# A change to a kernel

A Trainium2 kernel in Tile. Each change is traced through the code before it is run; then its result is given, and at the end why.

## The inputs

From the reference program:

~~~python
D_MODEL = 1024
BATCH = 1
SEQ = 512
DEPTH = 2
HEAD_DIM = 64
GRID_W = 64
BLOCK = 128
NA_HEADS = 8
NA_ROW_K = 8
NA_COL_K = 16
SW_Q_HEADS = 8
SW_KV_HEADS = 2
SW_WINDOW = 128
DIFF_HEADS = 4
N_BRANCH = 3
BRANCH_W = 512
D_FF = 2816
ROPE_THETA = 10000.0
EPS = 1e-6
NEG = -1e30
A_W = NA_HEADS * HEAD_DIM
B_QW = SW_Q_HEADS * HEAD_DIM
B_KVW = SW_KV_HEADS * HEAD_DIM
C_QKW = 2 * DIFF_HEADS * HEAD_DIM
C_VW = DIFF_HEADS * 2 * HEAD_DIM
SPLIT_SIZES = (A_W, A_W, A_W, B_QW, B_KVW, B_KVW, C_QKW, C_QKW, C_VW, N_BRANCH * D_MODEL)
IN_COLS = sum(SPLIT_SIZES)
kernel_name = "hybrid_natten_swa_diffattn_macaron_encoder"
_drawn_inputs = setup_inputs
def setup_inputs(seed: int = 0) -> dict:
    key = jax.random.key(seed)
    ks = jax.random.split(key, 24)
    L, D, F = DEPTH, D_MODEL, D_FF
    def nrm(k, shape, scale):
        return jax.random.normal(k, shape, jnp.float32) * scale
    def gain(k, n):
        return 1.0 + nrm(k, (L, n), 0.05)
    return {
        "x": nrm(ks[0], (BATCH, SEQ, D), 1.0),
        "ffn1_pre_g": gain(ks[1], D),
        "ffn1_w_gu": nrm(ks[2], (L, D, 2 * F), D ** -0.5),
        "ffn1_w_down": nrm(ks[3], (L, F, D), F ** -0.5),
        "ffn1_post_g": gain(ks[4], D),
        "mix_pre_g": gain(ks[5], D),
        "w_in": nrm(ks[6], (L, D, IN_COLS), D ** -0.5),
        "na_rpb": nrm(ks[7], (L, NA_HEADS, 2 * NA_ROW_K - 1, 2 * NA_COL_K - 1), 0.5),
        "sw_sink": nrm(ks[8], (L, SW_Q_HEADS), 1.0),
        "diff_lambda_q1": nrm(ks[9], (L, HEAD_DIM), 0.1),
        "diff_lambda_k1": nrm(ks[10], (L, HEAD_DIM), 0.1),
        "diff_lambda_q2": nrm(ks[11], (L, HEAD_DIM), 0.1),
        "diff_lambda_k2": nrm(ks[12], (L, HEAD_DIM), 0.1),
        "diff_subln_g": gain(ks[13], 2 * HEAD_DIM),
        "w_branch": nrm(ks[14], (L, N_BRANCH, BRANCH_W, D), BRANCH_W ** -0.5),
        "b_gate": nrm(ks[15], (L, N_BRANCH, D), 0.1),
        "w_out": nrm(ks[16], (L, D, D), D ** -0.5),
        "mix_post_g": gain(ks[17], D),
        "ffn2_pre_g": gain(ks[18], D),
        "ffn2_w_gu": nrm(ks[19], (L, D, 2 * F), D ** -0.5),
        "ffn2_w_down": nrm(ks[20], (L, F, D), F ** -0.5),
        "ffn2_post_g": gain(ks[21], D),
    }
def setup_inputs(seed=0):
    import zlib
    import numpy as np
    out = dict(_drawn_inputs(seed))
    spreads = {}
    factors = {'sw_sink': 8.0, 'diff_lambda_q1': 2.938, 'ffn2_post_g': 2.669}
    for name, (base, spread) in spreads.items():
        noise = np.random.default_rng([zlib.crc32(name.encode()), seed]).standard_normal(out[name].shape)
        drawn = base * np.exp(spread * noise) if base else spread * noise
        out[name] = __import__('jax').numpy.asarray(drawn.astype(out[name].dtype))
    for name, factor in factors.items():
        out[name] = (out[name] * factor).astype(out[name].dtype)
    return out
~~~

## The kernel

This version passes the check below. Parts that the changes do not touch are left out, as marked.

~~~python
import math
from contextlib import ExitStack
import numpy as np
import concourse.bass as bass
import concourse.tile as tile
from concourse import mybir
from concourse._compat import with_exitstack
F32 = mybir.dt.float32
F32R = mybir.dt.float32r
AF = mybir.ActivationFunctionType
ALU = mybir.AluOpType
AX = mybir.AxisListType
P = 128
L = 2
D = 1024
KD = D // P
T = 512
NT = T // P
FF = 2816
KF = FF // P
HALVES = (slice(0, T // 2), slice(T // 2, T))
WHOLE = slice(0, T)
EPS = 1e-6
NEG = -1e30
WB = 8
AHEAD = 2
# ... lines 27 to 29 left out
KS = 8
KP = KF - 2 * KS
# ... lines 32 to 35 left out
QA, KA, VA, QB, KB, VB, QC, KC, VC, GL = 0, 4, 8, 12, 16, 17, 18, 22, 26, 30
# ... lines 37 to 58 left out
ORDER = """
# ... lines 60 to 74 left out
    at = 1024
# ... lines 76 to 85 left out
    at = 0
# ... lines 87 to 94 left out
def encoder_kernel(ctx: ExitStack, tc: tile.TileContext, order, xT, wts, cols, rows, rpb, consts, tables, out):
    nc = tc.nc
    PSUM = bass.MemoryType.PSUM
    cp = ctx.enter_context(tc.tile_pool(name="cp", bufs=1))
    sb = ctx.enter_context(tc.tile_pool(name="sb", bufs=1))
    ps = ctx.enter_context(tc.tile_pool(name="ps", bufs=1, space=PSUM))
    dr = ctx.enter_context(tc.tile_pool(name="dr", bufs=1, space=bass.MemoryType.DRAM))
    phase = [None]
    BUFS = {"X": 6, "n": 2, "wr": 3, "wp": 4}
    ABUFS = {"f": {"t": 4, "x": 10}, "m": {"t": 5, "h": 4, "rr": 2, "tx": 5, "st": 16, "g": 10, "s": 2, "pt": 4}}
    PBUFS = {"mm": 4, "at": 3, "o": 1}
    def open_phase(kind):
        pool = ExitStack()
        phase[0] = (kind, pool.enter_context(tc.tile_pool(name=nm("ph"), bufs=1, reuse_waits="tile")))
# ... lines 109 to 111 left out
    def nm(s):
        serial[0] += 1
        return f"{s}{serial[0]}"
    def big(tag, dt=F32, shape=(P, T), name="v"):
        if tag in BUFS:
            return sb.tile(list(shape), dt, tag=tag, name=nm(name), bufs=BUFS[tag])
        kind, pool = phase[0]
        return pool.tile(list(shape), dt, tag=tag, name=nm(name), bufs=ABUFS[kind][tag])
    def small(tag, w=4, bufs=4):
        return sb.tile([P, w], F32, tag=tag, name=nm(tag), bufs=bufs)
    def bank(tag):
        return ps.tile([P, T], F32, tag=tag, name=nm(tag), bufs=PBUFS[tag])
    V, A, G, PE = nc.vector, nc.scalar, nc.gpsimd, nc.tensor
    def f(t):
        return t.bitcast(F32)
# ... lines 127 to 130 left out
    epst = cp.tile([P, 1], F32, tag="eps", name="eps")
# ... lines 132 to 136 left out
    ident = cons[:, 384:512]
# ... lines 138 to 140 left out
    HB = WB // 2
    stream = {"raw": [], "ready": [], "made": 0, "held": {}, "limit": 0, "stop": NTILES * 2, "later": [], "pace": 1, "eng": nc.scalar, "beside": []}
    def wpart(name, dt=F32R):
        t = sb.tile([P, 2, HB, P], dt, tag="wp", name=nm(name), bufs=BUFS["wp"])
        return t[:, 0], t[:, 1]
    def holder(tag):
        return lambda: [big(tag, F32R, (P, HB, P), name="w") for _ in range(2)]
    def fetch(parts, eng=None):
        raw = sb.tile([P, WB, P], F32, tag="wr", name=nm("wr"), bufs=BUFS["wr"])
        src = wts[len(stream["raw"])].rearrange("p (a b) -> p a b", b=P)
        for c in range(0, WB, WB // parts):
            cs = slice(c, c + WB // parts)
            (eng or stream["eng"]).dma_start(raw[:, cs, :], src[:, cs, :])
        stream["raw"].append(raw)
    def ensure(n):
        while stream["made"] < min(n, stream["stop"]):
# ... lines 157 to 159 left out
            raw = stream["raw"][i // 2][:, i % 2 * HB : i % 2 * HB + HB, :]
# ... lines 161 to 168 left out
    def step():
        n = len(order)
        if n % HB == 0:
            upto = n // HB + 1 + AHEAD
            if n // HB < stream["limit"]:
                upto = min(upto, stream["limit"])
# ... lines 175 to 189 left out
    extra, down, sums = [], {}, {}
    def quarter(k, u):
        return KP + KS * (int(k[1]) - 1) + 2 * u, HB * (int(k[0]) - 1)
    for l in range(L):
        for which in (1, 2):
            name = f"ffn{which}_w_down"
            places = {(k, u): quarter(k, u) for k in ("11", "12", "21", "22") for u in range(KS // 2)}
            places.update({(f"n{n + 1}", u): (2 * u, HB * n) for n in range(2) for u in range(KP // 2)})
            for key, (r, c) in places.items():
                src = wts[(NSTREAM + len(extra)) // WB].rearrange("p (a b) -> p a b", a=2)
                extra.extend((name, l, r + i, c + n) for i in range(2) for n in range(HB))
# ... lines 201 to 214 stand in the diff
        mark = G.tensor_copy(small("mark", 1, 2), src)
        with tc.issue_after(mark.ins):
            for call in calls:
                call()
    G.memset(ones, 1.0)
    G.memset(epst, EPS)
    nc.scalar.dma_start(colt, cols)
    A.activation(dummy, ones[:, 0:1], AF.Copy)
    kept = []
    def first_loads(hT):
        def load(hs, *bs):
            for b in bs:
                nc.sync.dma_start(hT[:, b, hs], xT[b * P : (b + 1) * P, hs])
# ... lines 228 to 237 left out
        for _ in range(WARM):
            PE.matmul(warm[:, :P], ones, ones, start=True, stop=True)
        V.tensor_scalar(out=half, in0=colt, scalar1=0.5, scalar2=None, op0=ALU.mult)
    def mm3(acc, w, x, start, stop):
        if len(x[0].shape) == 3:
            acc = acc.rearrange("p (a b) -> p a b", a=2)
        PE.matmul(acc, w[0], x[0], start=start, stop=False)
        PE.matmul(acc, w[0], x[1], start=False, stop=False)
        PE.matmul(acc, w[1], x[0], start=False, stop=stop)
    def dense(blocks, X, tags=("mm",), i=None, accs=None, ws=None, midway=None, hooks={}):
        accs = accs or [bank(tags[n % len(tags)]) for n in range(len(blocks))]
        kept = []
# ... lines 250 to 260 left out
    def dense1(name, l, c, X, r0=0, tag="mm", midway=None):
        return dense([(name, l, r0, c)], X, (tag,), midway=midway)[0]
    def split(src, tag="a", scale=None, shape=(P, T)):
        hi = big(tag, F32R, shape, name="hi")
        lo = big(tag, F32R, shape, name="lo")
        if scale is None:
            A.activation(hi, src, AF.Copy)
            V.tensor_tensor(out=lo, in0=src, in1=f(hi), op=ALU.subtract)
        else:
            A.activation(hi, src, AF.Copy, scale=scale)
            V.scalar_tensor_tensor(out=lo, in0=src, scalar=scale, in1=f(hi), op0=ALU.mult, op1=ALU.subtract)
        return hi, lo
# ... lines 273 to 284 left out
        V.tensor_scalar(out=ms[:, :nt], in0=tot[:, :nt], scalar1=1.0 / n, scalar2=EPS, op0=ALU.mult, op1=ALU.add)
        A.activation(r[:, :nt], ms[:, :nt], AF.Sqrt)
        V.reciprocal(out=r[:, :nt], in_=r[:, :nt])
        return spread(r, nt)
    class Squares:
        def __init__(self):
            self.acc, self.seen = None, []
        def add(self, eng, src, cs):
            if cs not in self.seen and WHOLE not in self.seen:
                if self.acc is None:
                    self.acc = big("t", name="ss")
                self.seen.append(cs)
                A.activation(self.acc[:, cs], src, AF.Square)
                return
            sq = big("t", name="sq")
            A.activation(sq[:, cs], src, AF.Square)
# ... lines 301 to 313 stand in the diff
        dense(first, X, (), 1, accs, ws)
        return accs
    def firsts_of(l, phase):
        if phase == 1:
            return [("w_in", l, 0, c) for c in (QA, KA, VA)]
        gu = f"ffn{1 if phase == 0 else 2}_w_gu"
        return [(gu, l, 0, 0), (gu, l, 0, KF), (gu, l, 0, 1)]
    def ordered():
        return tc.manual_schedule(engines={PE.engine, A.engine, V.engine})
    class Operand:
        def __init__(self, raw):
            form = (P, 2, KD // 2, T // 2)
            def tiles(tag, dt, name):
                return [sb.tile(list(form), dt, tag=tag, name=nm(name), bufs=BUFS[tag]) for _ in range(2)]
            self.hi, self.lo = [], []
            for _ in range(2):
                for part in (self.hi, self.lo):
                    part.append(sb.tile(list(form), F32R, tag="X", name=nm("X"), bufs=BUFS["X"]))
            self.raw = tiles("n", F32, "n") if raw else None
# ... lines 333 to 340 stand in the diff
            for n, x in enumerate(factors):
                if x != 1.0:
# ... lines 343 to 349 stand in the diff
        def gain(self, halves, name, l):
            at = l * ROWW + ROWS + GAINS.index(name) * D
# ... lines 352 to 414 stand in the diff
        for l in range(L):
            lam_init = 0.8 - 0.6 * math.exp(-0.3 * l)
            e = small("lam", 2, 2)
            for i in range(2):
                pr = small("lampr", 64, 1)
                V.tensor_tensor(out=pr, in0=rowt[:, l, 128 * i : 128 * i + 64], in1=rowt[:, l, 128 * i + 64 : 128 * i + 128], op=ALU.mult)
                V.tensor_reduce(out=e[:, i : i + 1], in_=pr, axis=AX.X, op=ALU.add)
# ... lines 422 to 429 left out
    def ffn(l, which, X, accs):
        gu, dn = f"ffn{which}_w_gu", f"ffn{which}_w_down"
        HK, HT = KD // 2, T // 2
        pool = phase[0][1]
        first = X is None
        plain = 6 if first else 4
        def z(tag, dt=F32R, shape=(P, 2, T)):
            return pool.tile(list(shape), dt, tag=tag, name=nm(tag), bufs=1)
        def spare(tag):
            def take():
                t = z(tag, shape=(P, 2, HB, P))
                return t[:, 0], t[:, 1]
            return take
# ... lines 443 to 445 left out
        between = None
        if first:
            hT = z("a1", F32, (P, KD, T))
            first_loads(hT)
            X = Operand(False)
            def operand(i):
                for b in range(KD):
                    src = hT[:, b, HALVES[i]]
                    p, q = (t[:, i, :] for t in X.blocks[b])
                    A.activation(p, src, AF.Copy, scale=gcol(b))
                    V.scalar_tensor_tensor(out=q, in0=src, scalar=gcol(b), in1=f(p), op0=ALU.mult, op1=ALU.subtract)
            operand(0)
            rowt = z("lt4", F32).rearrange("p a b -> p (a b)")[:, : L * ROWS].rearrange("p (a b) -> p a b", a=L)
            nc.sync.dma_start(rowt, rows.rearrange("(a b) -> a b", a=L)[:, :ROWS].partition_broadcast(P))
# ... lines 460 to 467 stand in the diff
        def place(m):
            if m < KP:
                if m == 0:
                    few.append(z("ap", F32, (P, KP, T)))
                acts[m] = few[0][:, m, :]
            elif m < KP + KS:
                if m == KP:
                    low2[0] = z("a1", F32, (P, 2, KS, HT))
                    low2[1] = []
                acts[m] = low2[0][:, :, m - KP, :]
            else:
                k = m - KP - KS
                if k % HK == 0:
                    low2[1].append(sb.tile([P, 2, HK, HT], F32, tag="n", name=nm("a2"), bufs=BUFS["n"]))
                acts[m] = low2[1][k // HK][:, :, k % HK, :]
# ... lines 483 to 490 stand in the diff
                    t = sb.tile([P, 2, T], F32R, tag="wp", name=nm("part"), bufs=BUFS["wp"])
                    parts.append([t[:, 0, :], t[:, 1, :]])
                else:
                    parts.append([big("t", F32R, name="part") for _ in range(2)])
            for k in range(2):
                p, q, a = PH[u][k], PL[u][k], few[0][:, 2 * u + k, :]
                A.activation(p, a, AF.Copy)
                V.tensor_tensor(out=q, in0=a, in1=f(p), op=ALU.subtract)
# ... lines 499 to 511 left out
        hi, lo, raw = {}, {}, {}
# ... lines 513 to 526 left out
        raws, W = {}, {}
# ... lines 528 to 536 left out
        def sum13(g):
            W[g]["r13"] = sb.tile([P, 2, HB, P], F32, tag="wp", name=nm("r13"), bufs=BUFS["wp"])
            base = raws[g][1][:, 1].unsqueeze(1).to_broadcast([P, 2, HK, P])
# ... lines 540 to 584 left out
        if first:
# ... lines 586 to 593 left out
            own = [sb.tile([P, 2, HK, HT], F32R, tag="X", name=nm("X"), bufs=BUFS["X"]) for _ in range(2)]
# ... lines 595 to 600 left out
            def keep(tb):
                d = dr.tile([P, D], F32, tag="kept", name=nm("kept"), bufs=2 * NT)
                for i in range(2):
                    tp = bank("o")
                    for k in range(HB):
                        PE.transpose(tp[:, k * P : (k + 1) * P], hT[:, HB * i + k, tb * P : (tb + 1) * P], ident)
                    t = big("t", name="h")
                    A.activation(t, tp, AF.Copy)
                    nc.sync.dma_start(d[:, i * T : (i + 1) * T], t)
                kept.append(d)
# ... lines 611 to 632 left out
            )
        )
        if not first:
            u1 = dense1(gu, l, KF + 1, X.blocks, tag="at")
        finish(0, g0, u0)
# ... lines 638 to 644 stand in the diff
            divide("21", X.hi[1][:, 1], X.lo[1][:, 1])
        sum2(0)
        low13(0)
        high12(0)
        low12(0)
# ... lines 650 to 661 left out
        def product(acc, w, x, start, stop):
            for k in range(HK):
                ws, xs = (w[0][:, k, :], w[1][:, k, :]), (hi[x][:, k, :], lo[x][:, k, :])
                for n, (i, j) in enumerate(((0, 0), (0, 1), (1, 0))):
                    PE.matmul(
                        acc, ws[i], xs[j], start=start and k == n == 0, stop=stop and k == HK - 1 and n == 2,
                        skip_group_check=True,
                    )
# ... lines 670 to 712 left out
        def gated(g):
            m = plain + g
            t, v = groups[g]["t"], groups[g]["v"]
            if m >= KP:
                t, v = two(t), two(v)
            V.tensor_tensor(out=place(m), in0=t, in1=v, op=ALU.mult)
        UNITS, LAST = KS // 2, KP // 2
# ... lines 720 to 738 stand in the diff
                V.scalar_tensor_tensor(out=q, in0=src, scalar=-1.0, in1=f(h), op0=ALU.mult, op1=ALU.subtract)
# ... lines 740 to 753 stand in the diff
            ks = slice(HK * c, HK * c + HK)
            if k == "t":
                return tau[c]
            j = int(k[1]) - 1
            return low2[0][:, j, ks, :] if k[0] == "1" else low2[1][c][:, j]
        def cut(k, src, c):
            if c == 0:
                forms[k] = [sb.tile([P, KS, HT], F32R, tag="X", name=nm("f" + k), bufs=BUFS["X"]) for _ in range(2)]
            ks = slice(HK * c, HK * c + HK)
# ... lines 763 to 779 left out
        for g in range(count):
            more, last = g + 1 < count, g + 1 == count
# ... lines 782 to 821 left out
            if more:
                low12(g + 1)
                sum4(g + 1)
                fetches(g + 2)
                p5(g)
                high24(g + 1)
            if g == count - 3:
# ... lines 829 to 841 stand in the diff
        t3(1)
        a, c, e, d = [], [], [], []
        b = seeds
        kept_v = {}
        def tok(t, k, tb):
# ... lines 847 to 850 left out
        def seven(s, accs, start, stop, tbs=(0, 1)):
            kind, u = seq[s]
            w = wsplit[s]
            for k in range(2):
                for tb in tbs:
                    x = tuple(tok(t, 2 * u + k, tb) for t in forms[kind])
                    unit(
                        accs[tb], x, (w[0][:, k, :], w[1][:, k, :]), start and u == k == 0,
                        stop and u == UNITS - 1 and k == 1,
                    )
        def straight(s, lows, highs, fresh, ends):
            kind, u = seq[s]
            w = wsplit[s]
            for k in range(2):
                for tb in (2, 3, 0, 1):
                    x = tuple(t[u][k][:, tb * P : (tb + 1) * P] for t in (PH, PL))
                    acc = lows[tb] if tb < 2 else highs[tb - 2]
                    unit(
                        acc, x, (w[0][:, k, :], w[1][:, k, :]), fresh and tb > 1 and u == k == 0,
                        ends and tb > 1 and u == LAST - 1 and k == 1,
                    )
        def plus(name, accs):
            for i in range(2):
# ... lines 874 to 885 stand in the diff
            hN = z("a1", F32, (P, NT, 2, T))
            gains = [halves(z("ht1", F32))] + ([halves(z("lt1", F32))] if following else [])
            def value(tb, n):
                return kept_v[("v1", "v2")[n] + ("1", "2")[tb // 2]][:, tb % 2, :]
# ... lines 890 to 908 stand in the diff
        jobs = {}
        def job(kind, u, *calls):
            jobs.setdefault(base[kind] + u, []).extend(calls)
        job("1", 3, at(settle, 0))
        job("7", 0, seed_b, at(settle, 1))
        job("7", 3, at(settle, 2))
        job("7", 1, at(both, ndiff, "t", "t", "11"))
        job("7", 2, at(both, cut, "6", "t"))
        job("n2", 0, at(copies, "v22", "ht4", c))
        job("n2", 1, at(both, ndiff, "t", "t", "21"))
        job("n2", 2, at(both, cut, "4", "t"))
        job("6", 0, at(plus, "v22", d))
        job("6", 1, at(both, diff, "12", "11", "12"))
        job("6", 2, at(both, cut, "2", "21"))
        job("4", 0, at(copies, "v21", "lt4", a))
        job("4", 1, at(both, cut, "5", "12"))
# ... lines 925 to 940 stand in the diff
            if kind == "1":
                seven(s, a, True, False)
            elif kind == "7":
                forms["7"] = forms["3"]
                seven(s, c, True, False)
            elif kind == "n2":
# ... lines 947 to 951 left out
            elif kind == "4":
                seven(s, c, False, True)
            elif kind == "n1":
                if u == 0:
                    e.extend((bank("at"), bank("o")))
                straight(s, b, e, True, False)
            elif kind == "2":
                seven(s, b, False, True)
# ... lines 960 to 992 stand in the diff
        return hand[0].X, accs
    def perm(ap):
        return ap.rearrange("p (r j c) -> p j r c", r=8, j=4)
    def natural(ap):
        return ap.rearrange("p (j r c) -> p j r c", r=8, j=4)
    def stacks(x, both):
        hi, lo = split(x, "tx")
# ... lines 1000 to 1012 left out
    def turn(x, heads):
        tp = bank("at")
        for b in range(NT):
            PE.transpose(tp[:, b * P : (b + 1) * P], x[:, b * P : (b + 1) * P], ident)
        if heads == 2:
            v = [big("st", F32R, (P, 2, 2, P), name="v") for _ in range(2)]
            for g in range(2):
                src = tp[:, g * 256 : g * 256 + 256].rearrange("p (b h d) -> p b h d", b=2, h=2)
                vv = v[g].rearrange("p b h (e d) -> p b h e d", e=2)
                A.activation(vv[:, :, :, 0, :], src, AF.Copy)
                V.tensor_tensor(out=vv[:, :, :, 1, :], in0=src, in1=f(v[g]).rearrange("p b h (e d) -> p b h e d", e=2)[:, :, :, 0, :], op=ALU.subtract)
            return lambda j, s: v[j // 2][:, j % 2, s, :]
        return split(tp, "st")
    def softmax_pv(sq, sk, vof, bias, scale, sink, odst, oview):
        ss, nmx = [], small("nmx")
        sall, at = big("s", shape=(P, NT * T), name="s"), 0
        for i in range(NT):
# ... lines 1030 to 1037 left out
            V.tensor_tensor_reduce(
                out=s, in0=sp, in1=bias(i), scale=-1.0, scalar=3e38, op0=ALU.add, op1=ALU.min,
                accum_out=nmx[:, i : i + 1],
# ... lines 1041 to 1051 left out
        V.reciprocal(out=l, in_=l)
# ... lines 1053 to 1055 left out
        for j in range(NT):
            i0, i1 = window(j)
            n = (i1 - i0) * P
            tp = bank("at")[:, :n]
# ... lines 1060 to 1068 left out
        V.tensor_tensor(out=odst, in0=oview(op[0:64, :]), in1=oview(t), op=ALU.add)
    def rope(acc, cosR, sinR):
        raw = big("tx", name="raw")
        A.activation(raw, acc, AF.Copy)
        sh = big("tx", name="sh")
        for q in range(4):
            o = q ^ 1
            nc.sync.dma_start(sh[32 * q : 32 * q + 32], raw[32 * o : 32 * o + 32])
        x = big("tx", name="x")
        V.tensor_tensor(out=x, in0=acc, in1=cosR, op=ALU.mult)
        G.tensor_tensor(out=sh, in0=sh, in1=sinR, op=ALU.mult)
        V.tensor_tensor(out=x, in0=x, in1=sh, op=ALU.add)
# ... lines 1081 to 1088 stand in the diff
        masks = {}
        for dst, c0 in ((cosR, 0), (sinR, 512)):
            nc.sync.dma_start(dst, tables[:, c0 : c0 + T])
        for c0, n in ((0, 512), (512, 384)):
            m = big("g", name="mask")
# ... lines 1094 to 1096 left out
        def biases(hd):
            raw = big("g", name="braw")
# ... lines 1099 to 1114 left out
        def plain(acc, p, scale=1.0):
            x = big("tx", name="x")
            A.activation(natural(x) if p else x, perm(acc) if p else acc, AF.Copy, scale=scale)
            return x
# ... lines 1119 to 1122 left out
        oa = [sb.tile([P, 4, T], F32R, tag="X", name=nm("oa"), bufs=BUFS["X"]) for _ in range(2)]
# ... lines 1124 to 1229 left out
        held = {}
        def do(u):
            kind, i = u[:2], int(u[2:] or 0)
            if kind == "qa":
                if i == 0:
                    held[u] = qkv_a(*first)
                else:
                    early = second if i == 1 else []
                    late = [dense1(w, l, c + i, X) for c in (QA, KA, VA)[len(early) :]]
# ... lines 1239 to 1247 left out
            elif kind == "ab":
                attn_b(i, held.pop(f"qb{i}"), *held["kb"])
            elif kind == "ac":
                attn_c(*held.pop(f"qc{i}"))
            elif kind == "fc":
                finish_c(i)
            elif kind[0] == "g":
# ... lines 1255 to 1283 stand in the diff
        for k in range(KD):
            wq = wquad("w_out", l, k, 0)
            for tb in range(NT):
# ... lines 1287 to 1312 stand in the diff
            X, accs = ffn(l, 1, X, accs)
        with open_phase("m"):
            X, accs = mixer(l, X, accs)
        with open_phase("f"):
            X, accs = ffn(l, 2, X, accs)
    assert len(order) == NSTREAM, (len(order), NSTREAM)
    order.extend(extra)
    assert len(order) == NBLOCKS
def build(order):
# ... lines 1322 to 1332 left out
    args = [nc.dram_tensor(f"in_{n}_dram", s, F32, kind="ExternalInput").ap() for n, s in shapes.items()]
    args.append(nc.dram_tensor("out_0_dram", (D, T), F32, kind="ExternalOutput").ap())
# ... lines 1335 to 1363 left out
    order = []
# ... lines 1365 to 1367 left out
~~~

## The check

Each version is built for the chip and then run in the instruction-level simulator with its race detector on. The run must end, and the outputs must be finite and agree with the reference within bounds. A version can fail by a data race, a semaphore race, a deadlock, NaN or inf, wrong values, a read of memory that it has not written, or a refusal by the build. The simulator fills memory that was never written with NaN and refuses most reads of bytes that still belong to an earlier tile. Tile gives a tile its slot at its first write; tiles of one tag take their slots in the order in which the code first writes them, while other ready work may be reordered; a deadlock over slots is found when the kernel is built.

## Change 1, to the kernel above

~~~diff
--- before.py
+++ after.py
@@ -201,14 +201,14 @@
                 down[l, which, key] = src
     def sum_up(l, which):
         steps = []
-        def begin_sum(key, old, u):
-            t = dr.tile([P, 2, T], F32, tag="sum", name=nm("sum"), bufs=L * 2 * 4 * (KS // 2))
-            G.dma_start(t, down[l, which, (old, u)] if old == "21" else sums[l, which, (old, u)])
+        def begin_sum(key, u):
+            t = dr.tile([P, 2, T], F32, tag="sum", name=nm("sum"), bufs=L * 2 * 2 * (KS // 2))
+            G.dma_start(t, down[l, which, ("21", u)])
             sums[l, which, (key, u)] = t
         def add_to(key, more, u):
             G.dma_start(sums[l, which, (key, u)], down[l, which, (more, u)], accum_op=ALU.add, max_dma_last_dim=4096)
-        for key, old, more in (("s3", "21", "11"), ("s2", "s3", "22"), ("s1", "21", "22"), ("s4", "s2", "12")):
-            steps.extend((lambda key=key, old=old, u=u: begin_sum(key, old, u)) for u in range(KS // 2))
+        for key, more in (("s3", "11"), ("s1", "22")):
+            steps.extend((lambda key=key, u=u: begin_sum(key, u)) for u in range(KS // 2))
             steps.extend((lambda key=key, more=more, u=u: add_to(key, more, u)) for u in range(KS // 2))
         return steps
     def paced(calls, src):
@@ -301,13 +301,14 @@
             eng.tensor_tensor(out=self.acc[:, cs], in0=self.acc[:, cs], in1=sq[:, cs], op=ALU.add)
     def finish_rms(s, rB):
         V.tensor_copy(rB, inv_rms(s.acc, D, NT))
-    def begin(X, first, spare, tags, hooks=(), between=None):
+    def announce(first, spare):
         assert len(order) % HB == 0
         at = len(order) // HB
         stream["limit"] = at + len(first) * KD // HB
         held = range(at + BUFS["wp"], stream["limit"])
         stream["held"] = dict(zip(held, spare))
         assert len(held) <= len(spare)
+    def begin(X, first, tags, hooks=(), between=None):
         accs, ws = dense(first, X, tags, 0, hooks=dict(hooks))
         if between:
             between()
@@ -333,8 +334,8 @@
             h = KD // 2
             self.blocks = [(self.hi[k // h][:, :, k % h, :], self.lo[k // h][:, :, k % h, :]) for k in range(KD)]
     class Handover:
-        def __init__(self, l, post, factors, following, gains, hold, value, raw, tags):
-            self.tags = tags
+        def __init__(self, l, post, factors, following, gains, hold, value, raw, banks):
+            self.banks = banks
             self.following, self.value, self.X, self.raw = following, value, None, raw
             self.hold = hold
             self.g1 = self.gain(gains[0], post, l)
@@ -343,7 +344,7 @@
                     V.tensor_scalar(out=self.g1[n], in0=self.g1[n], scalar1=x, scalar2=None, op0=ALU.mult)
             if following:
                 self.g2 = self.gain(gains[1], *following)
-            self.ss = [small("sh", 2, 8) for _ in range(NT)]
+            self.sums = {}
             for tb in range(NT):
                 for n in range(2):
                     nc.sync.dma_start(hold(tb, n), kept[tb][:, n * T : (n + 1) * T])
@@ -352,63 +353,87 @@
             for n in range(2):
                 nc.sync.dma_start(halves[n], rows[at + n * T : at + (n + 1) * T].partition_broadcast(P))
             return halves
-        def take(self, tb, n, src):
+        def square(self, key, src):
             junk = big("t", name="junk")
-            A.activation(junk, src, AF.Square, accum_out=self.ss[tb][:, n : n + 1])
+            s = self.sums[key] = small("sh", 1, 24)
+            A.activation(junk, src, AF.Square, accum_out=s)
+        def part(self, key):
+            s = self.sums[key]
+            V.tensor_scalar(out=s, in0=s, scalar1=1.0 / D, scalar2=EPS, op0=ALU.mult, op1=ALU.add)
+        def root(self, early, late):
+            s = self.sums[late]
+            A.activation(s, s, AF.Sqrt, scale=1.0 / D, bias=self.sums[early])
+        def over(self, key):
+            s = self.sums[key]
+            V.reciprocal(out=s, in_=s)
+        def gained(self, tb, n, src):
             V.tensor_tensor(out=self.value(tb, n), in0=src, in1=self.g1[n], op=ALU.mult)
-        def rms(self, ss):
-            r = small("rh", 1, 8)
-            V.tensor_tensor(out=r, in0=ss[:, 0:1], in1=ss[:, 1:2], op=ALU.add)
-            A.activation(r, r, AF.Sqrt, scale=1.0 / D, bias=epst)
-            V.reciprocal(out=r, in_=r)
-            return r
-        def merge(self, tb):
-            r = self.rms(self.ss[tb])
-            s2 = small("sh", 2, 8)
+        def early(self, tb, n, src):
+            self.square(("y", tb, n), src)
+            self.gained(tb, n, src)
+            self.part(("y", tb, n))
+        def add(self, tb, n, r):
+            h = self.hold(tb, n)
+            V.scalar_tensor_tensor(out=h, in0=self.value(tb, n), scalar=self.sums[r], in1=h, op0=ALU.mult, op1=ALU.add)
+            if self.following:
+                self.square(("h", tb, n), h)
+        def keep(self, tb):
+            if self.following:
+                d = dr.tile([P, D], F32, tag="kept", name=nm("kept"), bufs=2 * NT)
+                for n in range(2):
+                    nc.sync.dma_start(d[:, n * T : (n + 1) * T], self.hold(tb, n))
+                kept[tb] = d
+        def norm(self, tb, n):
+            r = self.sums["h", tb, 1]
+            V.scalar_tensor_tensor(
+                out=self.value(tb, n), in0=self.hold(tb, n), scalar=r, in1=self.g2[n], op0=ALU.mult, op1=ALU.mult
+            )
+        def late(self, tb, n, src, *between):
+            between = list(between)
+            def more():
+                if between:
+                    between.pop(0)()
+            self.square(("y", tb, n), src)
+            self.root(("y", tb, 1 - n), ("y", tb, n))
+            self.gained(tb, n, src)
+            more()
+            self.over(("y", tb, n))
+            self.add(tb, 0, ("y", tb, n))
+            self.add(tb, 1, ("y", tb, n))
+            if self.following:
+                self.part(("h", tb, 0))
+                self.root(("h", tb, 0), ("h", tb, 1))
+                more()
+                self.over(("h", tb, 1))
+                for i in range(2):
+                    self.norm(tb, i)
+            self.keep(tb)
+        def turn(self, tb):
+            src = self.value if self.following else self.hold
             for n in range(2):
-                y, h = self.value(tb, n), self.hold(tb, n)
-                V.scalar_tensor_tensor(out=h, in0=y, scalar=r, in1=h, op0=ALU.mult, op1=ALU.add)
-                if self.following:
-                    junk = big("t", name="junk")
-                    A.activation(junk, h, AF.Square, accum_out=s2[:, n : n + 1])
-            if not self.following:
-                for n in range(2):
-                    tp = bank(self.tags[n])
-                    for k in range(HB):
-                        PE.transpose(tp[:, k * P : (k + 1) * P], self.hold(tb, n)[:, k * P : (k + 1) * P], ident)
-                    o = self.value(tb, n)
-                    (A.activation(o, tp, AF.Copy) if n else V.tensor_copy(o, tp))
-                    nc.sync.dma_start(
-                        out[n * T : (n + 1) * T, tb * P : (tb + 1) * P].rearrange("(k p) t -> p k t", p=P),
-                        o.rearrange("p (k t) -> p k t", k=HB),
-                    )
-                return
-            d = dr.tile([P, D], F32, tag="kept", name=nm("kept"), bufs=2 * NT)
-            for n in range(2):
-                nc.sync.dma_start(d[:, n * T : (n + 1) * T], self.hold(tb, n))
-            kept[tb] = d
-            r = self.rms(s2)
-            for n in range(2):
-                x = self.value(tb, n)
-                V.scalar_tensor_tensor(out=x, in0=self.hold(tb, n), scalar=r, in1=self.g2[n], op0=ALU.mult, op1=ALU.mult)
-        def turn(self, tb):
+                for k in range(HB):
+                    PE.transpose(self.banks[tb][n][:, k * P : (k + 1) * P], src(tb, n)[:, k * P : (k + 1) * P], ident)
+        def operand(self, tb):
             if self.X is None:
                 self.X = Operand(self.raw)
-            raws = []
             for n in range(2):
-                x = self.value(tb, n)
-                tp = bank(self.tags[n])
-                for k in range(HB):
-                    PE.transpose(tp[:, k * P : (k + 1) * P], x[:, k * P : (k + 1) * P], ident)
-                src = tp.rearrange("p (k t) -> p k t", k=HB)
+                src = self.banks[tb][n].rearrange("p (k t) -> p k t", k=HB)
                 ts = slice(tb % 2 * P, tb % 2 * P + P)
                 hi, lo = self.X.hi[n][:, tb // 2, :, ts], self.X.lo[n][:, tb // 2, :, ts]
                 A.activation(hi, src, AF.Copy)
                 V.tensor_tensor(out=lo, in0=src, in1=f(hi), op=ALU.subtract)
-                if self.raw:
-                    raws.append((self.X.raw[n][:, tb // 2, :, ts], src))
-            for o, src in raws:
-                A.activation(o, src, AF.Copy)
+        def plain(self, tb):
+            for n in range(2 if self.raw else 0):
+                src = self.banks[tb][n].rearrange("p (k t) -> p k t", k=HB)
+                A.activation(self.X.raw[n][:, tb // 2, :, tb % 2 * P : tb % 2 * P + P], src, AF.Copy)
+        def result(self, tb):
+            for n in range(2):
+                o, src = self.value(tb, n), self.banks[tb][n]
+                (A.activation(o, src, AF.Copy) if n else V.tensor_copy(o, src))
+                nc.sync.dma_start(
+                    out[n * T : (n + 1) * T, tb * P : (tb + 1) * P].rearrange("(k p) t -> p k t", p=P),
+                    o.rearrange("p (k t) -> p k t", k=HB),
+                )
     def pair(name, dt=F32R):
         return big("x", dt, (P, 2, T), name=name)
     def prepare(rowt):
@@ -460,8 +485,9 @@
             between = lambda: operand(1)
         if first:
             stream["stop"] = len(order) // HB + 4 * plain
-            accs = begin(X.blocks, firsts_of(l, 0), [spare("ht1"), spare("lt1")], ("mm", "at"), (), between)
-            stream["beside"] = sum_up(l, which)
+            announce(firsts_of(l, 0), [spare("ht1"), spare("lt1")])
+            accs = begin(X.blocks, firsts_of(l, 0), ("mm", "at"), (), between)
+        stream["beside"] = sum_up(l, which)
         g0, u0, g1 = accs
         acts, low2, few = {}, [None, None], []
         PH, PL = [], []
@@ -483,8 +509,8 @@
             return acts[m]
         def beside(src):
             if stream["beside"]:
-                paced(stream["beside"][:2], src)
-                del stream["beside"][:2]
+                paced(stream["beside"][:1], src)
+                del stream["beside"][:1]
         def settle(u):
             for parts in (PH, PL):
                 if u < 2:
@@ -638,7 +664,8 @@
         finish(1, g1, u1)
         for m in range(2, plain):
             finish(m, dense1(gu, l, m, X.blocks), dense1(gu, l, KF + m, X.blocks, tag="at"))
-            beside(acts[m][:, 0:1])
+            if m > 3:
+                beside(acts[m][:, 0:1])
         while later:
             later.pop(0)()
         if first:
@@ -720,19 +747,36 @@
         seq = [(k, u) for k in ("1", "7", "n2", "6", "4", "n1", "2", "5", "3") for u in range(LAST if k[0] == "n" else UNITS)]
         base = {k: next(i for i, s in enumerate(seq) if s[0] == k) for k, _ in seq}
         wraw, wsplit, forms = {}, {}, {}
-        done = {"load": 0, "prep": 0}
-        place_of = {"1": "11", "2": "12", "4": "22", "7": "s3", "6": "s2", "5": "s1", "3": "s4", "n1": "n1", "n2": "n2"}
-        def load(s):
-            kind, u = seq[s]
-            if s < UNITS:
+        done = {"prep": 0}
+        following = ("mix_pre_g", l) if which == 1 else ("ffn1_pre_g", l + 1) if l + 1 < L else None
+        place_of = {"1": "11", "2": "12", "4": "22", "7": "s3", "5": "s1", "n1": "n1", "n2": "n2"}
+        sigma, ring = [], []
+        def load(kind, u, slot="wr"):
+            s = base[kind] + u
+            if slot == "wr":
                 wraw[s] = sb.tile([P, 2, T], F32, tag="wr", name=nm("wr"), bufs=BUFS["wr"])
+            elif slot == "sum":
+                wraw[s] = z(("ht3", "lt3", "ht2", "lt2")[u], F32)
+                sigma.append(wraw[s])
             else:
-                wraw[s] = z(("ht3", "lt3", "ht2", "lt2")[s % 4], F32)
+                if not ring:
+                    ring.append(z("ap", F32, (P, KP, T)))
+                wraw[s] = ring[0][:, 2 * slot : 2 * slot + 2, :]
             key = place_of[kind], u
             nc.sync.dma_start(wraw[s], (sums if key[0][0] == "s" else down)[l, which, key])
+        then = {
+            0: ("1", 3), 1: ("n2", 0), 2: ("n2", 1), 3: ("n2", 2), 8: ("4", 0), 9: ("4", 1), 10: ("4", 2),
+            15: ("n1", 2), 16: ("2", 0), 17: ("2", 1), 18: ("2", 2, 0), 19: ("2", 3, 1), 20: ("5", 0, 2),
+            24: ("5", 1, 0), 25: ("5", 2, 1), 26: ("5", 3, 2),
+        }
         def prep(s):
             kind, u = seq[s]
-            src = wraw.pop(s)
+            if kind in "63":
+                src = sigma[u]
+            else:
+                src = wraw[s] if kind == "4" else wraw.pop(s)
+            if kind == "6":
+                V.tensor_tensor(out=src, in0=src, in1=wraw[base["4"] + u], op=ALU.add)
             h, q = pair("wh"), pair("wl")
             if kind == "n2":
                 A.activation(h, src, AF.Copy, scale=-1.0)
@@ -740,14 +784,15 @@
             else:
                 A.activation(h, src, AF.Copy)
                 V.tensor_tensor(out=q, in0=src, in1=f(h), op=ALU.subtract)
+            if kind == "2":
+                V.tensor_tensor(out=sigma[u], in0=sigma[u], in1=src, op=ALU.add)
             wsplit[s] = h, q
-        def loads(n):
-            while done["load"] < min(n, len(seq)):
-                load(done["load"])
-                done["load"] += 1
+            if s in then:
+                load(*then[s])
+            elif following and 21 <= s <= 23:
+                fetch(1, nc.sync)
         def preps(n):
             while done["prep"] < min(n, len(seq)):
-                loads(done["prep"] + 1)
                 prep(done["prep"])
                 done["prep"] += 1
         def chunk(k, c):
@@ -829,13 +874,15 @@
                 cut("1", "11", 0)
             if g == count - 2:
                 cut("1", "11", 1)
-                loads(3)
+                for u in range(3):
+                    load("1", u)
             if g:
                 beside(acts[plain + g - 1][:, 0, 0:1] if plain + g > KP else acts[plain + g - 1][:, 0:1])
         assert not stream["beside"]
         region = ordered()
         region.__enter__()
-        loads(6)
+        for u in range(UNITS):
+            load("7", u, "sum")
         p3(count - 1)
         silu1(count - 1)
         gated(count - 1)
@@ -874,12 +921,10 @@
                 t = kept_v[name][:, i, :]
                 V.tensor_tensor(out=t, in0=accs[i], in1=t, op=ALU.add)
         def copies(name, tag, accs):
-            if tag:
-                kept_v[name] = z(tag, F32)
+            kept_v[name] = z(tag, F32)
             for i in range(2):
                 A.activation(kept_v[name][:, i, :], accs[i], AF.Copy)
         hand = []
-        following = ("mix_pre_g", l) if which == 1 else ("ffn1_pre_g", l + 1) if l + 1 < L else None
         def halves(t):
             return [t[:, n, :] for n in range(2)]
         def open_hand():
@@ -890,19 +935,36 @@
             hand.append(
                 Handover(
                     l, f"ffn{which}_post_g", (-0.5, 0.5), following, gains, lambda tb, n: hN[:, tb, n, :], value,
-                    which == 2, ("mm", "mm"),
+                    which == 2 and following is not None, [c, e, c, e],
                 )
             )
+            kept_v["v11"], kept_v["v12"] = ring[0][:, 0:2, :], ring[0][:, 2:4, :]
+        def move_plain():
+            for i in range(2):
+                share, v = big("t", name="share"), kept_v["v22"][:, i, :]
+                A.activation(share, e[i], AF.Copy)
+                V.tensor_tensor(out=a[i], in0=a[i], in1=share, op=ALU.add)
+                V.tensor_tensor(out=v, in0=v, in1=share, op=ALU.subtract)
         def first_rows():
-            t = z("ap", F32, (P, KP, T))
-            kept_v["v11"], kept_v["v12"] = t[:, 0:2, :], t[:, 2:4, :]
+            H = hand[0]
             for tb in range(2):
-                hand[0].take(tb, 0, b[tb])
-        def second_rows():
-            plus("v22", a)
-            copies("v12", None, a)
-            for tb in (2, 3):
-                hand[0].take(tb, 1, kept_v["v22"][:, tb - 2, :])
+                H.square(("y", tb, 0), b[tb])
+                H.root(("y", tb, 1), ("y", tb, 0))
+            for tb in range(2):
+                H.gained(tb, 0, b[tb])
+            for tb in range(2):
+                H.over(("y", tb, 0))
+                for n in range(2):
+                    H.add(tb, n, ("y", tb, 0))
+                H.keep(tb)
+                if following:
+                    H.part(("h", tb, 0))
+                    H.root(("h", tb, 0), ("h", tb, 1))
+            if following:
+                for tb in range(2):
+                    H.over(("h", tb, 1))
+                    for n in range(2):
+                        H.norm(tb, n)
         def seed_b():
             for i in range(2):
                 A.activation(b[i], a[i], AF.Copy)
@@ -925,16 +987,27 @@
         job("4", 3, open_hand)
         job("n1", 0, at(plus, "v21", c))
         job("n1", 1, at(both, cut, "3x", "22"))
-        job("n1", 2, lambda: [hand[0].take(tb, 1, kept_v["v21"][:, tb, :]) for tb in range(2)])
+        job("n1", 2, lambda: [hand[0].early(tb, 1, kept_v["v21"][:, tb, :]) for tb in range(2)])
+        job("2", 0, move_plain)
         job("5", 0, first_rows)
-        job("5", 1, lambda: hand[0].merge(0))
-        job("5", 3, lambda: hand[0].merge(1))
-        job("3", 0, second_rows)
+        upto = {7: 11, 8: 12, 9: 13, 10: 14, 26: 30, 27: 30, 28: 30, 29: 32, 30: 32}
+        def more_weights(n):
+            if following:
+                ensure(stream["made"] + n)
         for s, (kind, u) in enumerate(seq):
             for call in jobs.get(s, ()):
                 call()
-            loads(s + 8)
-            preps(s + 5)
+            preps(upto.get(s, s + 5))
+            if s == base["n1"] + LAST - 1:
+                if following:
+                    if which == 2:
+                        stream["stop"] = len(order) // HB + 4 * 4
+                    announce(firsts_of(*((l, 1) if which == 1 else (l + 1, 0))), [spare("ht3"), spare("lt3")])
+            if 23 <= s < 26:
+                more_weights(1 if s < 25 else 2)
+            if s == base["7"] + UNITS - 1:
+                for slot, which_load in enumerate((("4", 3), ("n1", 0), ("n1", 1))):
+                    load(*which_load, slot)
             if s == 0:
                 a.extend(bank("mm") for _ in range(2))
                 c.extend(bank("mm") for _ in range(2))
@@ -960,33 +1033,47 @@
             elif kind == "5":
                 seven(s, a, False, True)
             elif kind == "3" and u == 0:
+                forms["3"] = forms["3x"]
+                H, v22 = hand[0], kept_v["v22"]
+                def add22_(i):
+                    V.tensor_tensor(out=v22[:, i, :], in0=a[i], in1=v22[:, i, :], op=ALU.add)
+                def evict(tb):
+                    (H.operand if following else H.result)(tb)
+                add22_(0)
                 preps(len(seq))
-                forms["3"] = forms["3x"]
-                stream["eng"] = nc.sync
-                turns = [lambda tb=tb: hand[0].turn(tb) for tb in range(NT)]
-                if following:
-                    ensure(stream["made"] + 2)
-                    turns[0]()
-                for tb in range(2):
-                    for i in range(UNITS):
-                        seven(s + i, e, False, True, (tb,))
-                        if following and tb == 0 and i == 1:
-                            turns[1]()
-                    t = kept_v["v12"][:, tb, :]
-                    V.tensor_tensor(out=t, in0=e[tb], in1=t, op=ALU.add)
-                    hand[0].take(2 + tb, 0, t)
-                    hand[0].merge(2 + tb)
-                    if following:
-                        ensure(stream["made"] + 1)
+                add22_(1)
+                H.turn(0)
+                H.early(2, 1, v22[:, 0, :])
+                evict(0)
+                H.early(3, 1, v22[:, 1, :])
+                more_weights(2)
+                H.plain(0)
+                for i in range(UNITS):
+                    seven(s + i, a, False, True, (0,))
+                H.turn(1)
+                H.late(2, 0, a[0], lambda: None, lambda: evict(1))
+                H.plain(1)
+                for i in range(UNITS):
+                    seven(s + i, a, False, True, (1,))
+                if not following:
+                    H.turn(2)
+                    evict(2)
+                    H.late(3, 0, a[1])
+                    H.turn(3)
+                    evict(3)
         if following:
-            def held():
-                t = pair("w").rearrange("p a (b c) -> p a b c", c=P)
-                return t[:, 0], t[:, 1]
-            if which == 2:
-                stream["stop"] = len(order) // HB + 4 * 4
+            stream["eng"] = nc.sync
+            def second_block():
+                H.turn(2)
+                H.late(3, 0, a[1], lambda: None, lambda: evict(2))
+                H.plain(2)
+            def last_block():
+                H.turn(3)
+                evict(3)
+                H.plain(3)
             accs = begin(
-                hand[0].X.blocks, firsts_of(*((l, 1) if which == 1 else (l + 1, 0))), [held, held], ("at", "mm"),
-                ((2, turns[2]), (KD - 1, turns[3])),
+                H.X.blocks, firsts_of(*((l, 1) if which == 1 else (l + 1, 0))), ("at", "at", "mm"),
+                ((1, second_block), (KD - 2, last_block)),
             )
         region.__exit__(None, None, None)
         stream["eng"] = nc.scalar
@@ -1081,8 +1168,6 @@
         return x
     def mixer(l, op, first):
         w, X = "w_in", op.blocks
-        todo = sum_up(l, 2) + (sum_up(l + 1, 1) if l + 1 < L else [])
-        todo_n = len(todo)
         second = [dense1(w, l, c + 1, X) for c in (QA, KA)[:SECOND]]
         cosR = big("rr", name="cosR")
         sinR = big("rr", name="sinR")
@@ -1255,29 +1340,22 @@
                 gates("abc".index(kind[1]), i)
             elif kind[0] == "y":
                 combine("abc".index(kind[1]), kind[1], i)
-        steps = ORDER.split()
-        for n, u in enumerate(steps):
+        for u in ORDER.split():
             do(u)
-            ready = []
-            while todo and len(todo) * (len(steps) - 10) > (len(steps) - 10 - n) * todo_n:
-                ready.append(todo.pop(0))
-            if ready:
-                paced(ready, f(stream["tile"][1])[:, 0, 0:1])
-        assert not todo
         M = [split(merged[m], "st", 0.5) for m in range(KD)]
         hN = [big("s", shape=(P, 2, 2, T), name="h") for _ in range(2)]
         ys = [[big(tag, name="y") for tag in ("h", "t")] for _ in range(NT)]
         gain = sb.tile([P, 4, T], F32, tag="X", name=nm("gain"), bufs=BUFS["X"])
         gains = [[gain[:, 2 * i + n, :] for n in range(2)] for i in range(2)]
-        hand = Handover(
+        accs = [bank("at") for _ in range(3)] + [bank("o")]
+        H = Handover(
             l, "mix_post_g", (1.0, 1.0), ("ffn2_pre_g", l), gains, lambda tb, n: hN[tb // 2][:, tb % 2, n, :],
-            lambda tb, n: ys[tb][n], True, ("o", "at"),
+            lambda tb, n: ys[tb][n], True, [accs[0:2], accs[2:4]] * 2,
         )
         at = len(order) // HB
         stream["held"] = {at + KD + i: holder(tag) for i, tag in enumerate(HOLD_OUT)}
         def rows_of(k, tb):
             return tuple(t[:, tb * P : (tb + 1) * P] for t in M[k])
-        accs = [bank("at") for _ in range(3)] + [bank("o")]
         region = ordered()
         region.__enter__()
         stream["eng"] = nc.sync
@@ -1287,26 +1365,44 @@
                 mm3(accs[tb], rows_of(k, tb), wq, k == 0, k == KD - 1)
             ensure(min(stream["made"] + 1, at + 2 * KD))
         ws = [wquad("w_out", l, k, HB) for k in range(KD)]
+        stream["stop"] = len(order) // HB + 4 * 4
+        announce(firsts_of(l, 2), [holder("pt"), holder("rr")])
         last = [bank("mm") for _ in range(NT)]
-        turns = [lambda tb=tb: hand.turn(tb) for tb in range(NT)]
+        def product(tb, ks):
+            for k in ks:
+                mm3(last[tb], rows_of(k, tb), ws[k], k == 0, k == KD - 1)
+        def weights(n):
+            ensure(stream["made"] + n)
+        product(0, range(KD))
         for tb in range(NT):
-            for k in range(KD):
-                mm3(last[tb], rows_of(k, tb), ws[k], k == 0, k == KD - 1)
-                if tb > 1 and k == KD // 2 - 1:
-                    turns[tb - 2]()
-            if tb == 0:
-                for i in range(NT):
-                    hand.take(i, 0, accs[i])
-            hand.take(tb, 1, last[tb])
-            hand.merge(tb)
-            ensure(at + 2 * KD + tb + 1)
-        stream["stop"] = len(order) // HB + 4 * 4
-        first = begin(
-            hand.X.blocks, firsts_of(l, 2), [holder("tx")] * 2, ("at", "mm"), ((2, turns[2]), (KD - 1, turns[3])),
-        )
+            H.early(tb, 0, accs[tb])
+        weights(1)
+        product(1, range(KD))
+        H.late(0, 1, last[0], lambda: weights(1), lambda: None)
+        weights(1)
+        product(2, range(KD // 2))
+        H.turn(0)
+        product(2, range(KD // 2, KD))
+        H.late(1, 1, last[1], lambda: H.operand(0), lambda: weights(1))
+        H.plain(0)
+        weights(1)
+        product(3, range(KD // 2))
+        H.turn(1)
+        product(3, range(KD // 2, KD))
+        H.late(2, 1, last[2], lambda: weights(1), lambda: H.operand(1))
+        H.plain(1)
+        def second_block():
+            H.turn(2)
+            H.late(3, 1, last[3], lambda: None, lambda: H.operand(2))
+            H.plain(2)
+        def last_block():
+            H.turn(3)
+            H.operand(3)
+            H.plain(3)
+        first = begin(H.X.blocks, firsts_of(l, 2), ("mm",), ((1, second_block), (KD - 2, last_block)))
         region.__exit__(None, None, None)
         stream["eng"] = nc.scalar
-        return hand.X, first
+        return H.X, first
     X = accs = None
     for l in range(L):
         with open_phase("f"):
~~~

### Trace

1. The hunks in order.
 - `sum_up` keeps only s3 and s1, and the DRAM tag `sum` drops to 32 slots.
 - `announce` is split out of `begin`.
 - `Handover` takes fixed PSUM tiles `banks`. Its statistics become `small("sh", 1, 24)`. `take`/`merge` become `square`, `part`, `root`, `over`, `gained`, `early`, `add`, `keep`, `norm`, `late`, `turn`, `operand`, `plain`, `result`.
 - `ffn` runs `sum_up` in every call, and `beside` releases one step at a time.
 - `load` gets three kinds of slot: `wr`, sigma (ht3, lt3, ht2, lt2) and the `ap` ring. `prep` forms s2 and s4 on VectorE.
 - `move_plain` is new and `first_rows` gets a new body. Kind "3" accumulates in `a`.
 - `upto`, `more_weights` and the tail are new.
 - The mixer drops `todo`, reuses `accs` as transpose banks, and uses the new methods.

2. Is the pacing list emptied before `assert not stream["beside"]`? Two keys times (4 + 4) give 16 steps. With `plain` = 6, m = 4, 5 give 2 and g = 1..15 give 15, so 17 calls. With `plain` = 4, the early loop gives none and g = 1..17 give 17. Both cover 16. DRAM slots: 2 layers × 2 × 2 × 4 = 32, one for each sum made.

3. Does the sum algebra hold? `seq` bases: "1" 0, "7" 4, "n2" 8, "6" 11, "4" 15, "n1" 19, "2" 22, "5" 26, "3" 30, length 34. s3 = 21+11 sits in sigma. Prep of "6" adds `wraw[base["4"] + u]` (22), which is the old s2. Prep of "2" adds 12, which is the old s4, read by prep of "3". The old table had the same values.

4. Is every `wraw` loaded before its prep? Units 15, 16, 17 load in preps 8, 9, 10. Prep 11 runs at s = 8, prep 13 at s = 10. Unit 18 loads at s = 7 through `load(*which_load, slot)`, and prep 14 runs at s = 11. The ring tile replaces `few[0]`, whose last printed reader is `at(settle, 2)`, a job of s = 7 called before that load. Ring slot 0 holds 4.3, 2.2, then 5.1, each loaded after the previous prep. All of "5" is prepped by s = 25 (`preps(30)`), and `first_rows` writes v11 in slot 0 at s = 26. That order closes it.

5. Can the "x" pairs exceed 10 buffers? `s + 5` keeps units s..s+4 live, five pairs. At s = 11 the live ones are 11..15, and at s = 30 they are 30..33. The limit is never passed.

6. `announce` at s = 21 holds wparts at+4 and at+5 for ht3, lt3. `more_weights` gives 1, 1, 2 at s = 23, 24, 25 in the wp slots, whose PH/PL readers ended with "n1", then 2 more after `preps(len(seq))` has read the sigma tiles. The left-out body of `ensure` is not judged.

7. `move_plain` adds e (n1, high tokens) to `a` and subtracts it from v22. After "5", v22 + a cancels the share. After "3", `a` holds the former e + a, the value of v12. VectorE writes PSUM bank `a` between matmuls without start. The Trainium skill's PSUM page says such a write leaves the written-bits alone, and "1" set them over the full bank with start, so "5" and "3" add. Whether `unit` skips the group check is left out of view.

8. Banks in the tail. `[c, e, c, e]`: c was last read by `at(plus, "v21", c)`, e by `move_plain`. `begin` asks at, at, mm: `b` is free after `first_rows`, and a[0] is free after `late(2, ...)`. In the mixer, `begin` takes three mm banks while `last[3]` waits for `second_block`, and last[0..2] are read by then. No cycle over slots appears here.

9. Statistics: 8 "y" and 8 "h" tiles fit in 24. `root` computes sqrt(s/D + early/D + eps), with `part` run on the early one. `early(tb, 1, ...)` runs before `first_rows` for tb 0, 1 and before `late` for tb 2, 3. Correct.

10. Are both callbacks of `late` always run? `more()` pops one callable. The first call follows `self.gained(tb, n, src)`. The second stands inside `if self.following:` between `root` and `over`. In the mixer `following` is always set, so both run.

11. In `ffn` the call is `H.late(2, 0, a[0], lambda: None, lambda: evict(1))`, made outside any test of `following`. For l = 1, which = 2, `l + 1 < L` is 2 < 2, false, so `following` is None. The first `more()` pops `lambda: None`. The block with the second is skipped, and `evict(1)` stays in the list, never called.

12. Does another line store block 1 in that call? `H.turn(1)` only transposes into e[0], e[1]. `H.plain(1)` loops over `range(0)`, since `raw` is false. Then come `H.turn(2)`, `evict(2)`, `H.late(3, 0, a[1])`, `H.turn(3)`, `evict(3)`. `evict(0)` ran earlier. `result` is the only printed writer of `out`, for tb = 0, 2, 3. Columns `tb * P : (tb + 1) * P` with tb = 1, that is 128..255 of all 1024 rows, get no DMA. The removed `merge` stored every tb under `if not self.following`.

13. What does the missing store look like? The transposes into e go unread and are overwritten by `H.turn(3)` in PE order, which breaks no rule. No instruction reads the missing DRAM bytes, so nothing stops mid-run. The output tensor keeps its initial fill there, NaN in this simulator.

14. Forecast: slots, sums, banks and statistics close on the printed lines, and no earlier stop was found. The certain fault on every schedule is the lost `evict(1)` in the last ffn: a quarter of the output is never stored and comes out as NaN. Were the output buffer zeroed beforehand, the same fault would show as wrong values, which ranks second.

Verdict before the run: it produces NaN or inf (chance of passing: 3 in 100).

### Result

The version deadlocked.

~~~text
DeadlockException: Deadlock detected!
Tile w1689_8894 (needed by I-8895, InstActivation from kernel.py::165) is waiting for a slot of tag 'wp' of pool 'sb' (bufs=4); all of that tag's slots are held by w1646_8708, w1647_8711, w1661_8764, w1664_8796.
Tile wr1726_9247 (needed by I-9248, InstDMACopy from kernel.py::153) is waiting for a slot of tag 'wr' of pool 'sb' (bufs=3); all of that tag's slots are held by wr1688_8892, wr1711_9164, wr1720_9209.
If the tiles on a line above must be live at the same time, raise bufs= for their tag or give some of them another tag.
  line 1461, in kernel: nc = build(order)
  line 1431, in build: with tile.TileContext(nc) as tc:
~~~

## Trying a fix

ScalarE, in manual order, waits at `I-8895` for `w1689_8894`, a fifth `wp` tile. Counting names back through the mixer, w1646 and w1647 likely come from `step` running `AHEAD` during `ws`; w1661 and w1664 come from the first two `weights(1)`. The next two fill holders "pt" and "rr", completing the six parts announced. The fifth call, after `H.plain(0)`, asks for a seventh. The four holders are read until `begin`'s second pass, which needs operands ScalarE makes after this copy: a cycle. The `wr` line likely follows from `wr1688_8892`, that part's source. The change's `def weights(n)` ignores `stream["limit"]`. Capping it there also covers the sixth call; `more_weights` asks for exactly six. Separately, steps 11 and 12 hold: `late` must run `evict(1)` without `following`.

~~~diff
--- before.py
+++ after.py
@@ -408,4 +408,5 @@
                 for i in range(2):
                     self.norm(tb, i)
+            more()
             self.keep(tb)
         def turn(self, tb):
@@ -1373,5 +1374,5 @@
                 mm3(last[tb], rows_of(k, tb), ws[k], k == 0, k == KD - 1)
         def weights(n):
-            ensure(stream["made"] + n)
+            ensure(min(stream["made"] + n, stream["limit"]))
         product(0, range(KD))
         for tb in range(NT):
~~~

With the cap the mixer makes only the six parts announced, four in `wp` and two in holders, so ScalarE no longer waits for the product it feeds. The extra `more()` finds an empty list wherever `following` is set; in the last ffn it evicts block 1 before `H.turn(3)` overwrites `e`. No tile or bank is added. The remaining risk is a fault in later phases that the deadlock hid, or one in left-out lines; passing is more likely than not. Chance of passing: 70 in 100.

The patched version passed the check.

The run confirms that both patched hunks together pass; it was in the simulator, not on a chip, and neither hunk was tested alone. The cap cures the cycle. It gives up only the early preparation of two parts past the announced six. The account of `step` rested on left-out lines, as its "likely" says. `more_weights` has the same uncapped `ensure(stream["made"] + n)`; its six requests passed, so a cap there would be a safeguard.

## Why change 1 failed

A copy fixed in ScalarE's order may not wait for a slot whose last readers, here TensorE matmuls, themselves need work that comes later in that order. Before the change, `ensure(at + 2 * KD + tb + 1)` named an absolute part, so lookahead already made added nothing.

The second rule: each block of `out` needs its store in the last `ffn`, where `following` is None. The removed `merge` gave one to every `tb` under `if not self.following`.

On a chip. The build stops while the instructions are being ordered, so no program exists and nothing reaches a chip.

The trace in hindsight. Step 8 looked only at PSUM banks, and the patched run, which keeps those banks, does not contradict it there. Its closing "No cycle over slots appears here" does not hold for the mixer's `wp` slots, which it did not count. Step 6 had counted weight requests only for `ffn`; no step set the mixer's `weights(1)` calls, on top of the lookahead, against the announced parts. How far `step` had run ahead rests partly on left-out lines.

Step 14 was wrong that slots "close on the printed lines". Its forecast of a run that ends with NaN, and the verdict drawn from it, fall too. Steps 11 and 12 found a real second fault on the printed lines, and the patched version runs the dropped callback through the added `more()`. Step 13's NaN was not seen, since the build stopped first.

To carry over. When a change issues weight preparation by relative counts inside a fixed-order region, add the lookahead already made to the number of parts that the calls ask for and compare the sum with the announced limit, not only with the stream's stop. Any part past the slots and named holders must wait for matmuls that may be ordered behind it.
